# A change to a kernel

A Trainium2 kernel in Tile for eight cores. Each change is traced through the code before it is run; then its result is given, and at the end why.

## The inputs

From the reference program:

~~~python
D_MODEL = 1024
BATCH = 1
SEQ = 256
DEPTH = 2
DEC_BATCH = 1
DEC_SEQ = 1024
PAST_LEN = 128
N_MIXERS = 2
N_ATTN_LAYERS = (DEPTH + 1) // 2
N_CONV_LAYERS = DEPTH // 2
HEAD_DIM = 64
N_HEADS = D_MODEL // HEAD_DIM
N_KV_HEADS = 4
GROUP = N_HEADS // N_KV_HEADS
Q_DIM = N_HEADS * HEAD_DIM
KV_DIM = N_KV_HEADS * HEAD_DIM
QKV_DIM = Q_DIM + 2 * KV_DIM
Q_BLOCK = 128
GRID_W = 64
ROPE_AXIS_DIM = HEAD_DIM // 2
ROPE_THETA = 10000.0
CONV_WIDTH = 31
CONV_PAD = CONV_WIDTH // 2
FFN_DIM = ((8 * D_MODEL + 3 * 256 - 1) // (3 * 256)) * 256
RMS_EPS = 1e-6
LN_EPS = 1e-5
kernel_name = "hybrid_axial_gqa_conformer_encoder"
_first_inputs = setup_float32
_narrow_inputs = setup_float32
~~~

The reference program's inputs, by name, type and shape, before any split over the cores:

~~~text
x_prompt: bfloat16 [1, 256, 1024]
x_sample: bfloat16 [1, 1024, 1024]
attn_norm_g: bfloat16 [1, 1024]
w_qkv: bfloat16 [1, 1024, 1536]
q_norm_g: bfloat16 [1, 64]
k_norm_g: bfloat16 [1, 64]
w_o: bfloat16 [1, 1024, 1024]
conv_norm_g: bfloat16 [1, 1024]
conv_w_in: bfloat16 [1, 1024, 2048]
conv_b_in: bfloat16 [1, 2048]
dw_w: bfloat16 [1, 31, 1024]
dw_b: bfloat16 [1, 1024]
conv_ln_g: bfloat16 [1, 1024]
conv_ln_b: bfloat16 [1, 1024]
conv_w_out: bfloat16 [1, 1024, 1024]
conv_b_out: bfloat16 [1, 1024]
ffn_norm_g: bfloat16 [2, 1024]
w_gate: bfloat16 [2, 1024, 2816]
w_up: bfloat16 [2, 1024, 2816]
w_down: bfloat16 [2, 2816, 1024]
final_norm_g: bfloat16 [1024]
~~~

## The kernel

This version passes the check below. Parts that the changes do not touch are left out, as marked.

~~~python
from contextlib import ExitStack
import ml_dtypes
import numpy as np
import concourse.bass as bass
import concourse.tile as tile
from concourse import mybir
BF = mybir.dt.bfloat16
F32 = mybir.dt.float32
F16 = mybir.dt.float16
F32R = mybir.dt.float32r
A = mybir.AluOpType
AF = mybir.ActivationFunctionType
AX = mybir.AxisListType
ALL = ("core_a", "core_b", "hbm")
NS, NP, T = 128, 32, 160
FF = 2816
NF = FF // 128
WS = 160
NI, NE = 98, 62
WP = 64
W = WS + WP
RING = 26
def input_shard_spec():
    return {"x_prompt": (None, ALL, None), "x_sample": (None, ALL, None)}
def _rope_table():
    inv = (np.float32(10000.0) ** (-np.arange(0, 32, 2, dtype=np.float32) / np.float32(32))).astype(np.float32)
    out = np.zeros((8, 128, 2, T), np.float32)
    d = np.arange(128) % 64
    for r in range(8):
        loc = np.concatenate([np.arange(15, 113), np.arange(15), np.arange(113, 128)])
        tok = np.concatenate([128 * r + loc, 32 * r + np.arange(NP)])
        row = (tok // 64).astype(np.float32)
        col = (tok % 64).astype(np.float32)
        for p in range(128):
            a = (row if d[p] < 32 else col) * inv[d[p] % 16]
            out[r, p, 0] = np.cos(a)
            out[r, p, 1] = np.sin(a)
    return out
def _consts():
# ... lines 40 to 44 left out
    for m in range(128):
        if m % 32 < 16:
            c[m + 16, 3, m] = -1.0
        else:
            c[m - 16, 3, m] = 1.0
    for s in range(4):
# ... lines 51 to 54 left out
    return c
def bc(ap, n, axis=1):
    v = ap.unsqueeze(axis)
    shp = list(v.shape)
    shp[axis] = n
    return v.broadcast_to(shp)
def kernel(tc, ins, outs):
    nc = tc.nc
    PE, DVE, ACT, POOL = nc.tensor, nc.vector, nc.scalar, nc.gpsimd
    wq_d = ins["w_qkv"][0]
    grp = [list(range(8))]
    rope_d = nc.inline_tensor(_rope_table().reshape(8, 128, 2 * T), name="rope_tab")
    const_d = nc.inline_tensor(_consts().reshape(128, 640).astype(ml_dtypes.bfloat16), name="const_tab")
    with ExitStack() as es:
        P = es.enter_context(tc.sbuf_pool(name="persist", bufs=1))
        WT = es.enter_context(tc.sbuf_pool(name="wts", bufs=1))
        PS = es.enter_context(tc.psum_pool(name="psum", bufs=8))
        at = ExitStack()
        AP_ = at.enter_context(tc.sbuf_pool(name="attn", bufs=1))
        AW = at.enter_context(tc.sbuf_pool(name="attnw", bufs=2))
        def bank():
            return PS.tile([128, 512], F32, name="bk", tag="bk", bufs=8)
        def wblk(src, c0, k0=0, nk=8, gate=None):
            t = WT.tile([128, 8, 256], BF, name="wb", tag="wb", bufs=RING)
            if gate is not None:
                DVE.tensor_copy(t[0:1, 0, 0:1], gate)
            for a, b in ((0, nk // 2), (nk // 2, nk)):
                nc.sync.dma_start(
                    out=t[:, a:b, :],
                    in_=src[128 * (k0 + a) : 128 * (k0 + b), c0 : c0 + 256].rearrange("(k p) c -> p k c", p=128),
                )
            return t
        warm = AP_.tile([128, 512], BF, name="warm")
        DVE.memset(warm[:], 0.0)
        ACT.preload_act_table_set("natural_log_exp_and_others")
        wb_ = bank()
        for _ in range(10):
            PE.matmul(wb_[:], warm[:, 0:128], warm[:], start=True, stop=True)
        xs = AP_.tile([128, 1024], BF, name="xs")
        xp = AP_.tile([32, 1024], BF, name="xp")
        cst = P.tile([128, 640], BF, name="cst")
        vrA = AP_.tile([16, 128], BF, name="vrA")
        vrB = AP_.tile([96, 128], BF, name="vrB")
        DVE.memset(vrA[:], 0.0)
        DVE.memset(vrB[:], 0.0)
        nc.sync.dma_start(out=xs[0:98, :], in_=ins["x_sample"][0, 15:113, :])
        nc.scalar.dma_start(out=cst[:], in_=const_d[:, :])
        nc.sync.dma_start(out=xs[98:113, :], in_=ins["x_sample"][0, 0:15, :])
        nc.scalar.dma_start(out=xp[:], in_=ins["x_prompt"][0])
        nc.sync.dma_start(out=xs[113:128, :], in_=ins["x_sample"][0, 113:128, :])
        nc.sync.dma_start(out=vrA[0:8, :], in_=ins["attn_norm_g"][0].rearrange("(n c) -> n c", c=128))
        for i, nm in enumerate(("q_norm_g", "k_norm_g")):
            nc.scalar.dma_start(
                out=vrA[8 + i : 9 + i, :].rearrange("p (h c) -> p h c", h=2), in_=bc(ins[nm][0:1, :], 2)
            )
        wk_ = wblk(wq_d, 1024)
        wv_ = wblk(wq_d, 1280)
        wq = [wblk(wq_d, 256 * i) for i in range(4)]
        pid_p = nc.gpsimd.partition_id()
        rope = AP_.tile([128, 2, T], F32, name="rope")
        POOL.dma_start(out=rope[:], in_=rope_d[bass.ds(pid_p, 1), :, :].rearrange("r p (a t) -> (r p) a t", a=2))
        VR = {"ag": 0, "q_norm_g": 8, "k_norm_g": 9}
        dwr = AP_.tile([32, 1024], BF, name="dwr")
        def late_loads():
            r0 = 0
            for nm, ap in (
                ("fg0", ins["ffn_norm_g"][0]),
                ("fg1", ins["ffn_norm_g"][1]),
                ("cg", ins["conv_norm_g"][0]),
                ("bin", ins["conv_b_in"][0]),
                ("dwb", ins["dw_b"][0]),
                ("lng", ins["conv_ln_g"][0]),
                ("lnb", ins["conv_ln_b"][0]),
                ("bo", ins["conv_b_out"][0]),
                ("fin", ins["final_norm_g"]),
            ):
                n = ap.shape[0] // 128
                POOL.dma_start(out=vrB[r0 : r0 + n, :], in_=ap.rearrange("(n c) -> n c", c=128))
                VR[nm] = 16 + r0
                r0 += n
            POOL.dma_start(out=dwr[0:31, :], in_=ins["dw_w"][0])
        ident = cst[:, 0:128]
        ones = cst[:, 128:256]
        blk1 = cst[:, 256:384]
        rotT = cst[:, 384:512]
        sel = cst[:, 512:544]
        rep32 = cst[:, 576:608]
        def ffn_weights(li, gate=None):
            g, u = [], []
            for i in range(11):
                g.append(wblk(ins["w_gate"][li], 256 * i, gate=gate if i == 4 else None))
                u.append(wblk(ins["w_up"][li], 256 * i))
            d = [[wblk(ins["w_down"][li], 256 * i, k0, min(8, NF - k0)) for k0 in (0, 8, 16)] for i in range(4)]
            return g, u, d
        onesm = P.tile([128, 128], BF, name="onesm")
        DVE.memset(onesm[:], 1.0 / 1024)
        eps6 = P.tile([128, 2], F32, name="eps6")
        DVE.memset(eps6[:, 0:1], 1e-6)
        DVE.memset(eps6[:, 1:2], 1e-5)
        rs = AP_.tile([128, 2], F32, name="rs")
        DVE.memset(rs[:], 1.0)
        VA = AP_.tile([128, 8, 4, 65], BF, name="VA")
        VAp = AP_.tile([128, 2, 4, 65], BF, name="VAp")
        vl = AP_.tile([128, 2, 4, 65], BF, name="vl")
        DVE.memset(vl[:, :, :, 64:65], 1.0)
        x = P.tile([128, 8, T], F32, name="x")
        xg = P.tile([128, 8, T], BF, name="xg")
        sq = P.tile([128, 8, T], BF, name="sq")
        xn = AP_.tile([128, 8, T], F16, name="xn")
        junk = AP_.tile([128, 1024], BF, name="junk")
        junk2 = AP_.tile([32, 1024], BF, name="junk2")
        vec = P.tile([128, 112], F32, name="vec")
        vt = bank()
        ACT.activation(junk[:], xs[:], AF.Square, accum_out=rs[:, 0:1])
        DVE.scalar_tensor_tensor(junk2[:], xp[:], 1.0, xp[:], A.mult, A.mult, accum_out=rs[0:32, 1:2])
        def V(nm, i=0, n=1):
            return vec[:, VR[nm] + i : VR[nm] + i + n]
        tvs = []
        for hf in range(2):
            tv = bank()[:].bitcast(BF)[:, 0 : 4 * T].rearrange("p (c t) -> p c t", t=T)
            for c in range(4):
                cc = 4 * hf + c
                PE.transpose(tv[:, c, 0:NS], xs[:, 128 * cc : 128 * cc + 128], ident)
                PE.transpose(tv[:, c, NS:T], xp[:, 128 * cc : 128 * cc + 128], cst[0:32, 0:32])
            tvs.append(tv)
        PE.transpose(vt[:].bitcast(BF)[:, 0:16], vrA[:], cst[0:16, 0:16])
        DVE.tensor_copy(vec[:, 0:16], vt[:].bitcast(BF)[:, 0:16])
        for c in range(8):
            tv = tvs[c // 4][:, c % 4, :]
            if c % 2:
                ACT.activation(xn[:, c, :], tv, AF.Copy, scale=V("ag", c))
            else:
                DVE.tensor_scalar(xn[:, c, :], tv, V("ag", c), None, A.mult)
        em = AP_.tile([128, 2], F32, name="em")
        E = AP_.tile([128, T], F32R, name="E")
        DVE.tensor_scalar(em[:], rs[:], 64e-6 / 1024, 64e-12, A.mult, A.add)
        DVE.tensor_scalar(E[:], cst[:, 544:576].unsqueeze(1).broadcast_to([128, 5, 32]), 0.0, None, A.mult)
        DVE.tensor_scalar(E[:, 0:NS], ident, em[:, 0:1], None, A.mult)
        DVE.tensor_scalar(E[0:32, NS:T], cst[0:32, 0:32], em[0:32, 1:2], None, A.mult)
        ACT.activation(rs[:], rs[:], AF.Ln, bias=eps6[:, 0:1], scale=1.0 / 1024)
        ACT.activation(rs[:], rs[:], AF.Exp, scale=-0.5)
        cosq = AP_.tile([128, T], F32, name="cosq")
        sinq = AP_.tile([128, T], F32, name="sinq")
        cosk = AP_.tile([128, T], F32, name="cosk")
        rq = AP_.tile([128, 128], F32R, name="rq")
        rk = AP_.tile([128, 128], F32R, name="rk")
        blkr = AP_.tile([128, 128], F32R, name="blkr")
        onesr = AP_.tile([128, 128], F32R, name="onesr")
        POOL.tensor_copy(blkr[:], blk1)
        POOL.tensor_copy(onesr[:], ones)
        POOL.tensor_scalar(rk[:], rotT, V("k_norm_g"), None, A.mult)
        POOL.tensor_scalar(cosk[:], rope[:, 0, :], V("k_norm_g"), None, A.mult)
        POOL.tensor_scalar(rq[:], rotT, V("q_norm_g"), None, A.mult)
        POOL.tensor_scalar(cosq[:], rope[:, 0, :], V("q_norm_g"), 0.125, A.mult, A.mult)
        POOL.tensor_scalar(sinq[:], rope[:, 1, :], 0.125, None, A.mult)
        def x_resid():
            for hf in range(2):
                ACT.copy(x[:, 4 * hf : 4 * hf + 4, :], tvs[hf])
        cur_set = ["natural_log_exp_and_others"]
        def preload(nm):
            if cur_set[0] != nm:
                ACT.preload_act_table_set(nm)
                cur_set[0] = nm
        def rstd_from(ms, out, eps_ap, scale=1.0 / 1024):
            preload("natural_log_exp_and_others")
            ACT.activation(out, ms, AF.Ln, bias=eps_ap, scale=scale)
            ACT.activation(out, out, AF.Exp, scale=-0.5)
        def qk_unit(wb, tabs, out3):
            cosg, sing, rot = tabs
            pv = bank()[:, 0 : 2 * T].rearrange("p (c t) -> p c t", t=T)
            for i in range(2):
                for k in range(8):
                    PE.matmul(pv[:, i, :], wb[:, k, 128 * i : 128 * i + 128], xn[:, k, :], start=(k == 0), stop=(k == 7))
            yield
            s2 = AW.tile([128, 2, T], F32R, name="s2", tag="s2")
            ACT.activation(s2[:], pv, AF.Square)
            mv = bank()[:, 0 : 2 * T].rearrange("p (c t) -> p c t", t=T)
            PE.matmul(mv, onesr[:], bc(E[:], 2), start=True, stop=False)
            PE.matmul(mv, blkr[:], s2[:], start=False, stop=True)
            tt = AW.tile([128, 2, T], F32, name="tt", tag="tt")
            ACT.activation(tt[:], mv, AF.Ln, scale=1.0 / 64)
            ACT.activation(tt[:], tt[:], AF.Exp, scale=-0.5)
            qf = AW.tile([128, 2, T], F32R, name="qf", tag="qf")
            DVE.tensor_tensor(qf[:], pv, tt[:], A.mult)
            yield
            rv = bank()[:, 0 : 2 * T].rearrange("p (c t) -> p c t", t=T)
            PE.matmul(rv, rot[:], qf[:], start=True, stop=True)
            t1 = AW.tile([128, 2, T], F32, name="t1", tag="t1")
            POOL.tensor_tensor(t1[:], qf[:], bc(cosg[:], 2), A.mult)
            t2 = AW.tile([128, 2, T], F32, name="t2", tag="t2")
            DVE.tensor_tensor(t2[:], rv, bc(sing, 2), A.mult)
            DVE.tensor_tensor(out3, t1[:], t2[:], A.add)
        w4 = P.tile([128, 32, 8], BF, name="w4")
        dwT = AP_.tile([128, 8, 32], BF, name="dwT")
        POOL.memset(dwT[:], 0.0)
        def prep_vecs():
            vtb = bank()
            PE.transpose(vtb[:].bitcast(BF)[:, 0:96], vrB[:], cst[0:96, 0:96])
            DVE.tensor_copy(vec[:, 16:112], vtb[:].bitcast(BF)[:, 0:96])
            dtb = bank()[:].bitcast(BF)[:, 0:256].rearrange("p (c t) -> p c t", t=32)
            for c in range(8):
                PE.transpose(dtb[:, c, 0:31], dwr[0:31, 128 * c : 128 * c + 128], cst[0:31, 0:31])
            ACT.copy(dwT[:, :, 0:31], dtb[:, :, 0:31])
            w4v = w4[:].rearrange("p (c j) k -> p j c k", j=4)
            for j in range(4):
                for sh in range(4):
                    POOL.tensor_copy(
                        w4v[32 * sh : 32 * sh + 32, j, :, :],
                        dwT[32 * j : 32 * j + 32].rearrange("p c (k s) -> p s c k", s=4)[:, sh],
                    )
        kloc = AP_.tile([128, 2, T], F16, name="kloc")
        KT = AP_.tile([128, 8, 2, T], F16, name="KT")
        KX = AP_.tile([128, 8, 2, T], F16, name="KX")
        VP = AP_.tile([32, 8, 4, 65], BF, name="VP")
        QT = AP_.tile([128, 8, T], F16, name="QT")
        with tc.collective(replica_groups=grp, shared_outs=[KT[:], VA[:], VP[:]], sems=3) as cc:
            k_sem, v_sem, p_sem = cc.sems
            ku = qk_unit(wk_, (cosk, rope[:, 1, :], rk), kloc[:])
            next(ku)
            x_resid()
            pv = bank()
            for k in range(8):
                PE.matmul(pv[:, 0:256], xn[:, k, 0:NS], wv_[:, k, :], start=(k == 0), stop=(k == 7))
            next(ku)
            pv2 = bank()
            for k in range(8):
                PE.matmul(pv2[0:32, 0:256], xn[:, k, NS:T], wv_[:, k, :], start=(k == 0), stop=(k == 7))
            for _ in ku:
                pass
            cc.remote_dma_broadcast_einops(KT[:], kloc[:], remote_sem=k_sem, repeat="R p c t -> S p R c t")
            ACT.activation(vl[:, 0, :, 0:64], pv[:, 0:256].rearrange("p (k d) -> p k d", d=64), AF.Copy, scale=rs[:, 0:1])
            ACT.activation(
                vl[0:32, 1, :, 0:64], pv2[0:32, 0:256].rearrange("p (k d) -> p k d", d=64), AF.Copy, scale=rs[0:32, 1:2]
            )
            cc.remote_dma_broadcast_einops(VA[:], vl[:, 0], remote_sem=v_sem, repeat="R p c t -> S p R c t")
            cc.remote_dma_broadcast_einops(VP[:], vl[0:32, 1], remote_sem=p_sem, repeat="R p c t -> S p R c t")
            wo = [wblk(ins["w_o"][0], 256 * i, gate=kloc[0:1, 0, 0:1] if i == 0 else None) for i in range(4)]
            late_loads()
            qu = [qk_unit(wq[u], (cosq, sinq[:], rq), QT[:, 2 * u : 2 * u + 2, :]) for u in range(4)]
            for st in range(3 + 2):
                for u in range(4):
                    if 0 <= st - u // 2 < 3:
                        next(qu[u], None)
            prep_vecs()
            cc.wait_inc(k_sem, 16, acquire=[KT[:]])
            cc.wait_inc(v_sem, 16, acquire=[VA[:]])
            cc.wait_inc(p_sem, 16, acquire=[VP[:]])
        def kx(eng, pr, j):
            eng(KX[64 * j : 64 * j + 64, :, pr, :], KT[64 - 64 * j : 128 - 64 * j, :, pr, :])
        KTp = AP_.tile([128, 2, 8, NP], F16, name="KTp")
        KXp = AP_.tile([128, 2, 8, NP], F16, name="KXp")
        QTp = AP_.tile([128, 8, NP], F16, name="QTp")
        def prompt_copies(c):
            if c == 0:
                POOL.tensor_copy(QTp[:], QT[:, :, NS:T])
            if c in (1, 2):
                dst, src = ((KTp, KT), (KXp, KX))[c - 1]
                POOL.tensor_copy(dst[:], src[:, :, :, NS:T].rearrange("p r c t -> p c r t"))
            if c < 4:
                for R in (2 * c, 2 * c + 1):
                    POOL.tensor_copy(VAp[32 * (R % 4) : 32 * (R % 4) + 32, R // 4, :, :], VP[:, R, :, :])
        def Ks(kv, j):
            return KT if kv % 2 == j else KX
        OT = P.tile([128, 8, T], BF, name="OT")
        Ds, PTs = {}, {}
        def pass1(c):
            kv = c // 2
            nmh = AW.tile([128, 2, 2], F32, name="nmh", tag="nmh", bufs=4)
            for half in range(2):
                S = [bank(), bank()]
                for j in range(2):
                    PE.matmul(
                        S[j][:],
                        QT[64 * j : 64 * j + 64, c, 0:NS],
                        Ks(kv, j)[64 * j : 64 * j + 64, 4 * half : 4 * half + 4, kv // 2, 0:NS],
                        start=True,
                        stop=True,
                    )
                for j in range(2):
                    DVE.tensor_reduce(nmh[:, half, j : j + 1], S[j][:], AX.X, A.max, negate=True)
                yield
            D = AW.tile([128, 128], BF, name="D", tag="D", bufs=4)
            nm = AW.tile([128, 2], F32, name="nm", tag="nm", bufs=4)
            DVE.tensor_tensor(nm[:], nmh[:, 0, :], nmh[:, 1, :], A.min)
            for j in range(2):
                for h in range(2):
                    hs = slice(64 * h, 64 * h + 64)
                    POOL.tensor_tensor(
                        D[64 * j : 64 * j + 64, hs], ident[hs, hs], nm[hs, j : j + 1].broadcast_to([64, 64]), A.mult
                    )
            Ds[c] = D
        def pass2(c):
            kv = c // 2
            D = Ds[c]
            PT = AW.tile([128, 2, 8, 128], BF, name="PT", tag="PT", bufs=3)
            PTs[c] = PT
            for half in range(2):
                S = [bank(), bank()]
# ... lines 353 to 374 left out
        def av(c):
            kv = c // 2
            ob = bank()
            for j in range(2):
                for kb in range(8):
                    PE.matmul(
                        ob[:, 65 * j : 65 * j + 65],
                        PTs[c][:, j, kb, :],
                        VA[:, kb, kv, :],
                        start=(kb == 0),
                        stop=(kb == 7),
                    )
            obv = ob[:, 0:130].rearrange("p (h d) -> p h d", d=65)
            rc = AW.tile([128, 2, 1], F32, name="rc", tag="rc")
            DVE.reciprocal(rc[:], obv[:, :, 64:65])
            otok = AW.tile([128, 2, 64], BF, name="otok", tag="otok")
            for j in range(2):
                ACT.activation(otok[:, j, :], obv[:, j, 0:64], AF.Copy, scale=rc[:, j, :])
            yield
            tb = bank()[:].bitcast(BF)[:, 0:128]
            PE.transpose(tb, otok[:], ident)
            ACT.copy(OT[:, c, 0:NS], tb)
        NMp = AP_.tile([128, 4], F32, name="NMp")
        Dp = AP_.tile([128, 4, 128], BF, name="Dp")
        def prompt1():
            for hf in range(2):
                Sp = bank()
                for kk in range(2):
                    kv = 2 * hf + kk
                    for j in range(2):
                        PE.matmul(
                            Sp[64 * j : 64 * j + 64, 256 * kk : 256 * kk + 256],
                            QTp[64 * j : 64 * j + 64, 2 * kv : 2 * kv + 2, :],
                            (KTp if kv % 2 == j else KXp)[64 * j : 64 * j + 64, kv // 2, :, :],
                            start=True,
                            stop=True,
                        )
                DVE.tensor_reduce(
                    NMp[:, 2 * hf : 2 * hf + 2], Sp[:].rearrange("p (k t) -> p k t", t=256), AX.X, A.max, negate=True
                )
            POOL.tensor_tensor(Dp[:], bc(ident, 4), NMp[:].unsqueeze(2).broadcast_to([128, 4, 128]), A.mult)
        PTp = AP_.tile([128, 2, 4, 2, 64], BF, name="PTp")
        optok = AP_.tile([128, 4, 64], BF, name="optok")
        def prompt2():
            S = [bank(), bank()]
            for j in range(2):
                PE.matmul(
# ... lines 422 to 424 left out
                    start=True,
                    stop=False,
                )
            for kv in range(4):
                for b in range(2):
                    for j in range(2):
                        PE.matmul(
                            S[j][:, 256 * b + 64 * kv : 256 * b + 64 * kv + 64],
                            (KTp if kv % 2 == j else KXp)[64 * j : 64 * j + 64, kv // 2, 4 * b : 4 * b + 4, :],
                            QTp[64 * j : 64 * j + 64, 2 * kv : 2 * kv + 2, :],
                            start=False,
                            stop=(kv == 3 and b == 1),
                        )
            for j in range(2):
                ACT.activation(
                    PTp[:, :, :, j, :].rearrange("p b k q -> p (b k) q"),
                    S[j][:].rearrange("p (m q) -> p m q", q=64),
                    AF.Exp,
                )
        def prompt_av():
# ... lines 445 to 451 left out
            rc = AP_.tile([128, 4, 1], F32, name="rcp")
            DVE.reciprocal(rc[:], obv[:, :, 64:65])
            DVE.tensor_tensor(optok[:], obv[:, :, 0:64], rc[:].broadcast_to([128, 4, 64]), A.mult)
            tb = bank()
            for kv in range(4):
                PE.transpose(tb[:].bitcast(BF)[0:64, 128 * kv : 128 * kv + 128], optok[:, kv, :], ident)
            tv = tb[:].bitcast(BF)[0:64, 0:512].rearrange("p (k j h q) -> p k j h q", k=4, j=2, h=2)
            OTv = OT[:].rearrange("p (k h) t -> p k h t", h=2)
            for j in range(2):
                (ACT.copy if j else DVE.tensor_copy)(OTv[64 * j : 64 * j + 64, :, :, NS:T], tv[:, :, j, :, :])
        ET = mybir.EngineType
        with tc.manual_schedule(engines={ET.PE, ET.Activation, ET.DVE, ET.Pool}):
            kx(DVE.tensor_copy, 0, 1)
            kx(ACT.copy, 0, 0)
            kx(POOL.tensor_copy, 1, 1)
            kx(ACT.copy, 1, 0)
            for c in range(2):
                for _ in pass1(c):
                    pass
            avs = {}
            for c in range(8):
                g1 = pass1(c + 2) if c < 6 else iter(())
                g2 = pass2(c)
                next(g1, None)
                next(g2, None)
                if c > 1:
                    next(avs[c - 2], None)
                next(g1, None)
                next(g2, None)
                next(g1, None)
                if c > 0:
                    avs[c - 1] = av(c - 1)
                    next(avs[c - 1])
                prompt_copies(c)
                if c == 4:
                    prompt1()
                if c == 5:
                    prompt2()
                if c == 6:
                    prompt_av()
            avs[7] = av(7)
            next(avs[7])
            next(avs[6], None)
            next(avs[7], None)
        at.close()
        CP = es.enter_context(tc.sbuf_pool(name="conv", bufs=1, reuse_waits="tile"))
        FW = es.enter_context(tc.sbuf_pool(name="ffnw", bufs=2, reuse_waits="tile"))
        hT = CP.tile([128, NF, T], BF, name="hT")
        Wd = CP.tile([128, 32, 8, 32], BF, name="Wd", tag="Wd")
        U4 = CP.tile([128, 4, 8, W], BF, name="U4", tag="U4")
        ub_ = CP.tile([128, 8, W], BF, name="ubuf")
        ue = CP.tile([128, 2, 4, NE], BF, name="ue")
        EV = CP.tile([128, 2, 10, 4, NE], BF, name="EV")
        def resid_evac(pv, o0, n, lo, nt, gname):
            xv = x[:, o0 : o0 + n, lo : lo + nt]
            DVE.tensor_tensor(xv, pv, xv, A.add)
            if gname is not None:
                DVE.tensor_tensor(xg[:, o0 : o0 + n, lo : lo + nt], xv, bc(V(gname, o0, n), nt, 2), A.mult)
            ACT.activation(sq[:, o0 : o0 + n, lo : lo + nt], xv, AF.Square)
        def proj_resid(nk, lhs, rhs, gname, lo=0, nt=T):
            per = 512 // nt
# ... lines 513 to 525 left out
        def norm_rstd(nm):
            ms = bank()
            for c in range(8):
                PE.matmul(ms[:, 0:T], ones, sq[:, c, :], start=(c == 0), stop=(c == 7))
            r = P.tile([128, T], F32, name=nm)
            rstd_from(ms[:, 0:T], r[:], eps6[:, 0:1])
            return r
        def ffn_up(gb, ub, r):
            def mm(out, blks, ff, ks):
                for k in ks:
                    PE.matmul(
                        out,
                        blks[ff // 2][:, k, 128 * (ff % 2) : 128 * (ff % 2) + 128],
                        xg[:, k, :],
                        start=(k == 0),
                        stop=(k == 7),
                    )
            def evac(gv, uv, f0, n):
                tg = FW.tile([128, 3, T], F32, name="tg", tag="tg")
                sg = FW.tile([128, 3, T], BF, name="sg", tag="sg")
                tu = FW.tile([128, 3, T], BF, name="tu", tag="tu")
                DVE.tensor_tensor(tg[:, 0:n, :], gv, bc(r[:], n), A.mult)
                ACT.activation(sg[:, 0:n, :], tg[:, 0:n, :], AF.Silu)
                DVE.tensor_tensor(tu[:, 0:n, :], uv, bc(r[:], n), A.mult)
                DVE.tensor_tensor(hT[:, f0 : f0 + n, :], sg[:, 0:n, :], tu[:, 0:n, :], A.mult)
            S = [[bank(), bank()] for _ in range(3)]
# ... lines 552 to 559 left out
            for f0 in range(3, NF, 3):
                n = min(3, NF - f0)
                S = [bank(), bank()]
# ... lines 563 to 568 left out
        def down_lhs(db):
            return lambda k, o: db[o // 2][k // 8][:, k % 8, 128 * (o % 2) : 128 * (o % 2) + 128]
        with tc.manual_schedule(engines={ET.PE, ET.Activation, ET.DVE, ET.Pool}):
            def wo_mm(out, o, ks):
                for k in ks:
                    PE.matmul(
                        out, wo[o // 2][:, k, 128 * (o % 2) : 128 * (o % 2) + 128], OT[:, k, :], start=(k == 0), stop=(k == 7)
                    )
# ... lines 577 to 603 left out
            def conv_in(out, c, gi, lo, n):
                wt = ci[2 * (c // 2) + gi]
                for k in range(8):
                    PE.matmul(
                        out, wt[:, k, 128 * (c % 2) : 128 * (c % 2) + 128], xg[:, k, lo : lo + n], start=(k == 0), stop=(k == 7)
                    )
            def glu_tt(pb, c0, nc_, lo, n):
                tag = FW.tile([128, nc_, 2, n], F32, name="tag", tag="tag%d" % n)
# ... lines 612 to 618 left out
                for i in range(nc_):
                    th = FW.tile([128, n], F32, name="th", tag="th%d" % n, bufs=6)
# ... lines 621 to 623 left out
            def glu_out(g, dst):
                tag, ths, c0 = g
                for i, th in enumerate(ths):
                    DVE.scalar_tensor_tensor(dst(c0 + i), tag[:, i, 0, :], V("bin", c0 + i), th[:], A.add, A.mult)
            def u4_copies(hs):
                i = 0
                for j in range(4):
                    for sh in range(4):
# ... lines 632 to 639 left out
                        i += 1
            def halo(hf):
                hs = slice(4 * hf, 4 * hf + 4)
                left = EV[:, hf, bass.ds(pid, 1), :, :].rearrange("p r c t -> p (r c) t")
                right = EV[:, hf, bass.ds(pid + 2, 1), :, :].rearrange("p r c t -> p (r c) t")
                DVE.tensor_copy(ub_[:, hs, 0:15], left[:, :, 15:30])
                DVE.tensor_copy(ub_[:, hs, 143:158], right[:, :, 0:15])
                DVE.tensor_copy(ub_[:, hs, WS : WS + 15], left[:, :, 47:62])
                DVE.tensor_copy(ub_[:, hs, WS + 47 : WS + 62], right[:, :, 30:45])
            def a_mm(hf):
                pb = bank()
                for c in range(4):
                    for gi in range(2):
                        a = NE * (2 * c + gi)
                        conv_in(pb[:, a : a + NE], 4 * hf + c, gi, NI, NE)
                return pb
            def b_mm(c):
                pb = bank()
                for i in range(2):
                    for gi in range(2):
                        a = NI * (2 * i + gi)
                        conv_in(pb[:, a : a + NI], c + i, gi, 0, NI)
                return pb
            def u_edge(c):
                return ue[:, c // 4, c % 4, :]
            def u_int(c):
                return ub_[:, c, 30 : 30 + NI]
            def ub_edges(hf):
                hs = slice(4 * hf, 4 * hf + 4)
                for w0, e0, n in ((15, 0, 15), (128, 15, 15), (WS + 15, 30, 32)):
                    POOL.tensor_copy(ub_[:, hs, w0 : w0 + n], ue[:, hf, :, e0 : e0 + n])
            for c in range(8):
                POOL.tensor_scalar(x[:, c, :], x[:, c, :], V("bo", c), None, A.add)
            with tc.collective(replica_groups=grp, shared_outs=[EV[:]], sems=2) as cc:
                def send(hf):
                    cc.remote_dma_broadcast_einops(
                        EV[:, hf, 1:9, :, :], ue[:, hf], remote_sem=cc.sems[hf], repeat="R p c t -> S p R c t"
                    )
# ... lines 678 to 693 left out
                gb2 = glu_tt(b_mm(4), 4, 2, 0, NI)
                cc.wait_inc(cc.sems[0], 16, acquire=[EV[:, 0]])
                halo(0)
                u4_copies(slice(0, 4))
                gb3 = glu_tt(b_mm(6), 6, 2, 0, NI)
                glu_out(gb2, u_int)
                cc.wait_inc(cc.sems[1], 16, acquire=[EV[:, 1]])
                halo(1)
                u4_copies(slice(4, 6))
# ... lines 703 to 705 left out
            ND = WS + NP
            v = CP.tile([128, 8, T], BF, name="v")
            v2 = CP.tile([128, 8, T], BF, name="v2")
            z = CP.tile([128, 8, T], BF, name="z")
            musq = P.tile([128, T], F32, name="musq")
            var = P.tile([128, T], F32, name="var")
# ... lines 712 to 732 left out
            def stats(c0):
                for c in range(c0, c0 + 2):
                    for i, src in enumerate((v, v2)):
                        PE.matmul(st[i][:, 0:T], onesm[:], src[:, c, :], start=(c == 0), stop=(c == 7))
# ... lines 737 to 746 left out
            for c in range(0, 8, 2):
                d = FW.tile([128, 2, T], F32, name="d", tag="d", bufs=2)
# ... lines 749 to 758 left out
            def co_mm(out, o, k):
                PE.matmul(
                    out, co[o // 2][:, k, 128 * (o % 2) : 128 * (o % 2) + 128], z[:, k, :], start=(k == 0), stop=(k == 7)
                )
            def co_evac(pv, o0, n):
                for lo, m, t0 in ((0, 98, 15), (98, 15, 0), (113, 47, 113)):
                    xv = x[:, o0 : o0 + n, lo : lo + m]
                    DVE.tensor_tensor(xv, pv[:, :, t0 : t0 + m], xv, A.add)
                xv = x[:, o0 : o0 + n, :]
                DVE.tensor_tensor(xg[:, o0 : o0 + n, :], xv, bc(V("fg1", o0, n), T, 2), A.mult)
                ACT.activation(sq[:, o0 : o0 + n, :], xv, AF.Square)
# ... lines 770 to 782 left out
            EYs = (CP.tile([128, 8, 1024], BF, name="EYI", tag="Wd"), CP.tile([128, 8, 1024], BF, name="EYE", tag="U4"))
            rt = P.tile([128, 2], F32, name="rt")
            yo = CP.tile([128, 2, 1024], BF, name="yo")
            regs = ((0, NI), (NI, NE))
            with tc.collective(replica_groups=grp, shared_outs=[EYs[0][:], EYs[1][:]], sems=2) as cc:
# ... lines 788 to 801 left out
                for ri in range(2):
                    cc.wait_inc(cc.sems[ri], 16, acquire=[EYs[ri][:]])
            so = outs[1][0].rearrange("(r p) f -> p r f", p=128)
            po = outs[0][0].rearrange("(r p) f -> p r f", p=32)
# ... lines 806 to 811 left out
~~~

## The check

Each version is built for the chip and then run in the instruction-level simulator with its race detector on. The run must end, and the outputs must be finite and agree with the reference within bounds. A version can fail by a data race, a semaphore race, a deadlock, NaN or inf, wrong values, a read of memory that it has not written, or a refusal by the build. The simulator fills memory that was never written with NaN and refuses most reads of bytes that still belong to an earlier tile. Tile gives a tile its slot at its first write; tiles of one tag take their slots in the order in which the code first writes them, while other ready work may be reordered; a deadlock over slots is found when the kernel is built.

## Change 1, to the kernel above

~~~diff
--- before.py
+++ after.py
@@ -20,6 +20,7 @@
 WP = 64
 W = WS + WP
 RING = 26
+WARM0 = 8
 def input_shard_spec():
     return {"x_prompt": (None, ALL, None), "x_sample": (None, ALL, None)}
 def _rope_table():
@@ -84,37 +85,30 @@
                     in_=src[128 * (k0 + a) : 128 * (k0 + b), c0 : c0 + 256].rearrange("(k p) c -> p k c", p=128),
                 )
             return t
-        warm = AP_.tile([128, 512], BF, name="warm")
-        DVE.memset(warm[:], 0.0)
-        ACT.preload_act_table_set("natural_log_exp_and_others")
-        wb_ = bank()
-        for _ in range(10):
-            PE.matmul(wb_[:], warm[:, 0:128], warm[:], start=True, stop=True)
+        ET = mybir.EngineType
+        VR = {"ag": 0, "q_norm_g": 8, "k_norm_g": 9}
         xs = AP_.tile([128, 1024], BF, name="xs")
         xp = AP_.tile([32, 1024], BF, name="xp")
         cst = P.tile([128, 640], BF, name="cst")
         vrA = AP_.tile([16, 128], BF, name="vrA")
         vrB = AP_.tile([96, 128], BF, name="vrB")
-        DVE.memset(vrA[:], 0.0)
-        DVE.memset(vrB[:], 0.0)
+        dwr = AP_.tile([32, 1024], BF, name="dwr")
         nc.sync.dma_start(out=xs[0:98, :], in_=ins["x_sample"][0, 15:113, :])
+        nc.scalar.dma_start(out=vrA[0:8, :], in_=ins["attn_norm_g"][0].rearrange("(n c) -> n c", c=128))
+        nc.sync.dma_start(out=xs[98:113, :], in_=ins["x_sample"][0, 0:15, :])
         nc.scalar.dma_start(out=cst[:], in_=const_d[:, :])
-        nc.sync.dma_start(out=xs[98:113, :], in_=ins["x_sample"][0, 0:15, :])
-        nc.scalar.dma_start(out=xp[:], in_=ins["x_prompt"][0])
         nc.sync.dma_start(out=xs[113:128, :], in_=ins["x_sample"][0, 113:128, :])
-        nc.sync.dma_start(out=vrA[0:8, :], in_=ins["attn_norm_g"][0].rearrange("(n c) -> n c", c=128))
         for i, nm in enumerate(("q_norm_g", "k_norm_g")):
             nc.scalar.dma_start(
                 out=vrA[8 + i : 9 + i, :].rearrange("p (h c) -> p h c", h=2), in_=bc(ins[nm][0:1, :], 2)
             )
+        nc.sync.dma_start(out=xp[:], in_=ins["x_prompt"][0])
         wk_ = wblk(wq_d, 1024)
         wv_ = wblk(wq_d, 1280)
         wq = [wblk(wq_d, 256 * i) for i in range(4)]
         pid_p = nc.gpsimd.partition_id()
         rope = AP_.tile([128, 2, T], F32, name="rope")
         POOL.dma_start(out=rope[:], in_=rope_d[bass.ds(pid_p, 1), :, :].rearrange("r p (a t) -> (r p) a t", a=2))
-        VR = {"ag": 0, "q_norm_g": 8, "k_norm_g": 9}
-        dwr = AP_.tile([32, 1024], BF, name="dwr")
         def late_loads():
             r0 = 0
             for nm, ap in (
@@ -129,10 +123,10 @@
                 ("fin", ins["final_norm_g"]),
             ):
                 n = ap.shape[0] // 128
-                POOL.dma_start(out=vrB[r0 : r0 + n, :], in_=ap.rearrange("(n c) -> n c", c=128))
+                nc.sync.dma_start(out=vrB[r0 : r0 + n, :], in_=ap.rearrange("(n c) -> n c", c=128))
                 VR[nm] = 16 + r0
                 r0 += n
-            POOL.dma_start(out=dwr[0:31, :], in_=ins["dw_w"][0])
+            nc.sync.dma_start(out=dwr[0:31, :], in_=ins["dw_w"][0])
         ident = cst[:, 0:128]
         ones = cst[:, 128:256]
         blk1 = cst[:, 256:384]
@@ -147,16 +141,12 @@
             d = [[wblk(ins["w_down"][li], 256 * i, k0, min(8, NF - k0)) for k0 in (0, 8, 16)] for i in range(4)]
             return g, u, d
         onesm = P.tile([128, 128], BF, name="onesm")
-        DVE.memset(onesm[:], 1.0 / 1024)
         eps6 = P.tile([128, 2], F32, name="eps6")
-        DVE.memset(eps6[:, 0:1], 1e-6)
-        DVE.memset(eps6[:, 1:2], 1e-5)
         rs = AP_.tile([128, 2], F32, name="rs")
-        DVE.memset(rs[:], 1.0)
         VA = AP_.tile([128, 8, 4, 65], BF, name="VA")
         VAp = AP_.tile([128, 2, 4, 65], BF, name="VAp")
         vl = AP_.tile([128, 2, 4, 65], BF, name="vl")
-        DVE.memset(vl[:, :, :, 64:65], 1.0)
+        warm = AP_.tile([128, 512], BF, name="warm")
         x = P.tile([128, 8, T], F32, name="x")
         xg = P.tile([128, 8, T], BF, name="xg")
         sq = P.tile([128, 8, T], BF, name="sq")
@@ -164,53 +154,19 @@
         junk = AP_.tile([128, 1024], BF, name="junk")
         junk2 = AP_.tile([32, 1024], BF, name="junk2")
         vec = P.tile([128, 112], F32, name="vec")
-        vt = bank()
-        ACT.activation(junk[:], xs[:], AF.Square, accum_out=rs[:, 0:1])
-        DVE.scalar_tensor_tensor(junk2[:], xp[:], 1.0, xp[:], A.mult, A.mult, accum_out=rs[0:32, 1:2])
+        em = AP_.tile([128, 2], F32, name="em")
+        E = AP_.tile([128, T], F32R, name="E")
+        rq = AP_.tile([128, 128], F32R, name="rq")
+        rk = AP_.tile([128, 128], F32R, name="rk")
+        dq = AP_.tile([128, 128], F32R, name="dq")
+        dk = AP_.tile([128, 128], F32R, name="dk")
+        blkr = AP_.tile([128, 128], F32R, name="blkr")
+        onesr = AP_.tile([128, 128], F32R, name="onesr")
+        w4 = P.tile([128, 32, 8], BF, name="w4")
+        dwT = AP_.tile([128, 8, 32], BF, name="dwT")
+        cur_set = ["natural_log_exp_and_others"]
         def V(nm, i=0, n=1):
             return vec[:, VR[nm] + i : VR[nm] + i + n]
-        tvs = []
-        for hf in range(2):
-            tv = bank()[:].bitcast(BF)[:, 0 : 4 * T].rearrange("p (c t) -> p c t", t=T)
-            for c in range(4):
-                cc = 4 * hf + c
-                PE.transpose(tv[:, c, 0:NS], xs[:, 128 * cc : 128 * cc + 128], ident)
-                PE.transpose(tv[:, c, NS:T], xp[:, 128 * cc : 128 * cc + 128], cst[0:32, 0:32])
-            tvs.append(tv)
-        PE.transpose(vt[:].bitcast(BF)[:, 0:16], vrA[:], cst[0:16, 0:16])
-        DVE.tensor_copy(vec[:, 0:16], vt[:].bitcast(BF)[:, 0:16])
-        for c in range(8):
-            tv = tvs[c // 4][:, c % 4, :]
-            if c % 2:
-                ACT.activation(xn[:, c, :], tv, AF.Copy, scale=V("ag", c))
-            else:
-                DVE.tensor_scalar(xn[:, c, :], tv, V("ag", c), None, A.mult)
-        em = AP_.tile([128, 2], F32, name="em")
-        E = AP_.tile([128, T], F32R, name="E")
-        DVE.tensor_scalar(em[:], rs[:], 64e-6 / 1024, 64e-12, A.mult, A.add)
-        DVE.tensor_scalar(E[:], cst[:, 544:576].unsqueeze(1).broadcast_to([128, 5, 32]), 0.0, None, A.mult)
-        DVE.tensor_scalar(E[:, 0:NS], ident, em[:, 0:1], None, A.mult)
-        DVE.tensor_scalar(E[0:32, NS:T], cst[0:32, 0:32], em[0:32, 1:2], None, A.mult)
-        ACT.activation(rs[:], rs[:], AF.Ln, bias=eps6[:, 0:1], scale=1.0 / 1024)
-        ACT.activation(rs[:], rs[:], AF.Exp, scale=-0.5)
-        cosq = AP_.tile([128, T], F32, name="cosq")
-        sinq = AP_.tile([128, T], F32, name="sinq")
-        cosk = AP_.tile([128, T], F32, name="cosk")
-        rq = AP_.tile([128, 128], F32R, name="rq")
-        rk = AP_.tile([128, 128], F32R, name="rk")
-        blkr = AP_.tile([128, 128], F32R, name="blkr")
-        onesr = AP_.tile([128, 128], F32R, name="onesr")
-        POOL.tensor_copy(blkr[:], blk1)
-        POOL.tensor_copy(onesr[:], ones)
-        POOL.tensor_scalar(rk[:], rotT, V("k_norm_g"), None, A.mult)
-        POOL.tensor_scalar(cosk[:], rope[:, 0, :], V("k_norm_g"), None, A.mult)
-        POOL.tensor_scalar(rq[:], rotT, V("q_norm_g"), None, A.mult)
-        POOL.tensor_scalar(cosq[:], rope[:, 0, :], V("q_norm_g"), 0.125, A.mult, A.mult)
-        POOL.tensor_scalar(sinq[:], rope[:, 1, :], 0.125, None, A.mult)
-        def x_resid():
-            for hf in range(2):
-                ACT.copy(x[:, 4 * hf : 4 * hf + 4, :], tvs[hf])
-        cur_set = ["natural_log_exp_and_others"]
         def preload(nm):
             if cur_set[0] != nm:
                 ACT.preload_act_table_set(nm)
@@ -219,8 +175,7 @@
             preload("natural_log_exp_and_others")
             ACT.activation(out, ms, AF.Ln, bias=eps_ap, scale=scale)
             ACT.activation(out, out, AF.Exp, scale=-0.5)
-        def qk_unit(wb, tabs, out3):
-            cosg, sing, rot = tabs
+        def qk_unit(wb, dg, rot, out3):
             pv = bank()[:, 0 : 2 * T].rearrange("p (c t) -> p c t", t=T)
             for i in range(2):
                 for k in range(8):
@@ -228,25 +183,23 @@
             yield
             s2 = AW.tile([128, 2, T], F32R, name="s2", tag="s2")
             ACT.activation(s2[:], pv, AF.Square)
+            qc = AW.tile([128, 2, T], F32R, name="qc", tag="qc")
+            qs = AW.tile([128, 2, T], F32R, name="qs", tag="qs")
+            DVE.tensor_tensor(qc[:], pv, bc(rope[:, 0, :], 2), A.mult)
+            DVE.tensor_tensor(qs[:], pv, bc(rope[:, 1, :], 2), A.mult)
+            yield
             mv = bank()[:, 0 : 2 * T].rearrange("p (c t) -> p c t", t=T)
             PE.matmul(mv, onesr[:], bc(E[:], 2), start=True, stop=False)
             PE.matmul(mv, blkr[:], s2[:], start=False, stop=True)
+            rv = bank()[:, 0 : 2 * T].rearrange("p (c t) -> p c t", t=T)
+            PE.matmul(rv, dg[:], qc[:], start=True, stop=False)
+            PE.matmul(rv, rot[:], qs[:], start=False, stop=True)
             tt = AW.tile([128, 2, T], F32, name="tt", tag="tt")
             ACT.activation(tt[:], mv, AF.Ln, scale=1.0 / 64)
             ACT.activation(tt[:], tt[:], AF.Exp, scale=-0.5)
-            qf = AW.tile([128, 2, T], F32R, name="qf", tag="qf")
-            DVE.tensor_tensor(qf[:], pv, tt[:], A.mult)
             yield
-            rv = bank()[:, 0 : 2 * T].rearrange("p (c t) -> p c t", t=T)
-            PE.matmul(rv, rot[:], qf[:], start=True, stop=True)
-            t1 = AW.tile([128, 2, T], F32, name="t1", tag="t1")
-            POOL.tensor_tensor(t1[:], qf[:], bc(cosg[:], 2), A.mult)
-            t2 = AW.tile([128, 2, T], F32, name="t2", tag="t2")
-            DVE.tensor_tensor(t2[:], rv, bc(sing, 2), A.mult)
-            DVE.tensor_tensor(out3, t1[:], t2[:], A.add)
-        w4 = P.tile([128, 32, 8], BF, name="w4")
-        dwT = AP_.tile([128, 8, 32], BF, name="dwT")
-        POOL.memset(dwT[:], 0.0)
+            DVE.tensor_tensor(out3, rv, tt[:], A.mult)
+            yield
         def prep_vecs():
             vtb = bank()
             PE.transpose(vtb[:].bitcast(BF)[:, 0:96], vrB[:], cst[0:96, 0:96])
@@ -255,6 +208,7 @@
             for c in range(8):
                 PE.transpose(dtb[:, c, 0:31], dwr[0:31, 128 * c : 128 * c + 128], cst[0:31, 0:31])
             ACT.copy(dwT[:, :, 0:31], dtb[:, :, 0:31])
+        def prep_w4():
             w4v = w4[:].rearrange("p (c j) k -> p j c k", j=4)
             for j in range(4):
                 for sh in range(4):
@@ -267,38 +221,93 @@
         KX = AP_.tile([128, 8, 2, T], F16, name="KX")
         VP = AP_.tile([32, 8, 4, 65], BF, name="VP")
         QT = AP_.tile([128, 8, T], F16, name="QT")
-        with tc.collective(replica_groups=grp, shared_outs=[KT[:], VA[:], VP[:]], sems=3) as cc:
-            k_sem, v_sem, p_sem = cc.sems
-            ku = qk_unit(wk_, (cosk, rope[:, 1, :], rk), kloc[:])
-            next(ku)
-            x_resid()
-            pv = bank()
-            for k in range(8):
-                PE.matmul(pv[:, 0:256], xn[:, k, 0:NS], wv_[:, k, :], start=(k == 0), stop=(k == 7))
-            next(ku)
-            pv2 = bank()
-            for k in range(8):
-                PE.matmul(pv2[0:32, 0:256], xn[:, k, NS:T], wv_[:, k, :], start=(k == 0), stop=(k == 7))
-            for _ in ku:
-                pass
-            cc.remote_dma_broadcast_einops(KT[:], kloc[:], remote_sem=k_sem, repeat="R p c t -> S p R c t")
-            ACT.activation(vl[:, 0, :, 0:64], pv[:, 0:256].rearrange("p (k d) -> p k d", d=64), AF.Copy, scale=rs[:, 0:1])
-            ACT.activation(
-                vl[0:32, 1, :, 0:64], pv2[0:32, 0:256].rearrange("p (k d) -> p k d", d=64), AF.Copy, scale=rs[0:32, 1:2]
-            )
-            cc.remote_dma_broadcast_einops(VA[:], vl[:, 0], remote_sem=v_sem, repeat="R p c t -> S p R c t")
-            cc.remote_dma_broadcast_einops(VP[:], vl[0:32, 1], remote_sem=p_sem, repeat="R p c t -> S p R c t")
-            wo = [wblk(ins["w_o"][0], 256 * i, gate=kloc[0:1, 0, 0:1] if i == 0 else None) for i in range(4)]
-            late_loads()
-            qu = [qk_unit(wq[u], (cosq, sinq[:], rq), QT[:, 2 * u : 2 * u + 2, :]) for u in range(4)]
-            for st in range(3 + 2):
-                for u in range(4):
-                    if 0 <= st - u // 2 < 3:
-                        next(qu[u], None)
-            prep_vecs()
-            cc.wait_inc(k_sem, 16, acquire=[KT[:]])
-            cc.wait_inc(v_sem, 16, acquire=[VA[:]])
-            cc.wait_inc(p_sem, 16, acquire=[VP[:]])
+        with tc.manual_schedule(engines={ET.PE, ET.Activation, ET.DVE, ET.Pool}):
+            DVE.memset(warm[:], 0.0)
+            ACT.preload_act_table_set("natural_log_exp_and_others")
+            wb_ = bank()
+            for _ in range(WARM0):
+                PE.matmul(wb_[:], warm[:, 0:128], warm[:], start=True, stop=True)
+            DVE.memset(vrB[:], 0.0)
+            DVE.memset(onesm[:], 1.0 / 1024)
+            DVE.memset(eps6[:, 0:1], 1e-6)
+            DVE.memset(eps6[:, 1:2], 1e-5)
+            DVE.memset(rs[:], 1.0)
+            DVE.memset(vl[:, :, :, 64:65], 1.0)
+            POOL.memset(dwT[:], 0.0)
+            DVE.tensor_scalar(E[:], cst[:, 544:576].unsqueeze(1).broadcast_to([128, 5, 32]), 0.0, None, A.mult)
+            POOL.tensor_copy(blkr[:], blk1)
+            POOL.tensor_copy(onesr[:], ones)
+            vt = bank()
+            PE.transpose(vt[:].bitcast(BF)[:, 0:10], vrA[0:10, :], cst[0:10, 0:10])
+            DVE.tensor_copy(vec[:, 0:10], vt[:].bitcast(BF)[:, 0:10])
+            tvs = []
+            for hf in range(2):
+                tv = bank()[:].bitcast(BF)[:, 0 : 4 * T].rearrange("p (c t) -> p c t", t=T)
+                for c in range(4):
+                    cc_ = 4 * hf + c
+                    PE.transpose(tv[:, c, 0:NS], xs[:, 128 * cc_ : 128 * cc_ + 128], ident)
+                    PE.transpose(tv[:, c, NS:T], xp[:, 128 * cc_ : 128 * cc_ + 128], cst[0:32, 0:32])
+                tvs.append(tv)
+            for _ in range(4):
+                PE.matmul(wb_[:], warm[:, 0:128], warm[:], start=True, stop=True)
+            ACT.activation(junk[:], xs[:], AF.Square, accum_out=rs[:, 0:1])
+            for c in range(8):
+                tv = tvs[c // 4][:, c % 4, :]
+                if c in (3, 5, 7):
+                    ACT.activation(xn[:, c, :], tv, AF.Copy, scale=V("ag", c))
+                else:
+                    DVE.tensor_scalar(xn[:, c, :], tv, V("ag", c), None, A.mult)
+            ACT.activation(junk2[:], xp[:], AF.Square, accum_out=rs[0:32, 1:2])
+            DVE.tensor_scalar(dk[:], ident, V("k_norm_g"), None, A.mult)
+            DVE.tensor_scalar(rk[:], rotT, V("k_norm_g"), None, A.mult)
+            POOL.tensor_scalar(rq[:], rotT, V("q_norm_g"), 0.125, A.mult, A.mult)
+            POOL.tensor_scalar(dq[:], ident, V("q_norm_g"), 0.125, A.mult, A.mult)
+            DVE.tensor_scalar(em[:], rs[:], 64e-6 / 1024, 64e-12, A.mult, A.add)
+            DVE.tensor_scalar(E[:, 0:NS], ident, em[:, 0:1], None, A.mult)
+            DVE.tensor_scalar(E[0:32, NS:T], cst[0:32, 0:32], em[0:32, 1:2], None, A.mult)
+            ACT.activation(rs[:], rs[:], AF.Ln, bias=eps6[:, 0:1], scale=1.0 / 1024)
+            ACT.activation(rs[:], rs[:], AF.Exp, scale=-0.5)
+            ACT.copy(x[:, 0:4, :], tvs[0])
+            DVE.tensor_copy(x[:, 4:8, :], tvs[1])
+            with tc.collective(replica_groups=grp, shared_outs=[KT[:], VA[:], VP[:]], sems=3) as cc:
+                k_sem, v_sem, p_sem = cc.sems
+                ku = qk_unit(wk_, dk, rk, kloc[:])
+                qu = [qk_unit(wq[u], dq, rq, QT[:, 2 * u : 2 * u + 2, :]) for u in range(4)]
+                next(ku)
+                pv = bank()
+                for k in range(8):
+                    PE.matmul(pv[:, 0:256], xn[:, k, 0:NS], wv_[:, k, :], start=(k == 0), stop=(k == 7))
+                next(ku)
+                next(ku)
+                next(qu[0])
+                next(ku)
+                cc.remote_dma_broadcast_einops(KT[:], kloc[:], remote_sem=k_sem, repeat="R p c t -> S p R c t")
+                ACT.activation(
+                    vl[:, 0, :, 0:64], pv[:, 0:256].rearrange("p (k d) -> p k d", d=64), AF.Copy, scale=rs[:, 0:1]
+                )
+                cc.remote_dma_broadcast_einops(VA[:], vl[:, 0], remote_sem=v_sem, repeat="R p c t -> S p R c t")
+                wo = [wblk(ins["w_o"][0], 256 * i, gate=kloc[0:1, 0, 0:1] if i == 0 else None) for i in range(4)]
+                late_loads()
+                pv2 = bank()
+                for k in range(8):
+                    PE.matmul(pv2[0:32, 0:256], xn[:, k, NS:T], wv_[:, k, :], start=(k == 0), stop=(k == 7))
+                next(qu[0])
+                next(qu[1])
+                next(qu[0])
+                ACT.activation(
+                    vl[0:32, 1, :, 0:64], pv2[0:32, 0:256].rearrange("p (k d) -> p k d", d=64), AF.Copy, scale=rs[0:32, 1:2]
+                )
+                cc.remote_dma_broadcast_einops(VP[:], vl[0:32, 1], remote_sem=p_sem, repeat="R p c t -> S p R c t")
+                next(qu[0])
+                for u in (1, 2, 3):
+                    next(qu[u])
+                    if u < 3:
+                        next(qu[u + 1])
+                    next(qu[u])
+                    next(qu[u])
+                cc.wait_inc(k_sem, 16, acquire=[KT[:]])
+                cc.wait_inc(v_sem, 16, acquire=[VA[:]])
+                cc.wait_inc(p_sem, 16, acquire=[VP[:]])
         def kx(eng, pr, j):
             eng(KX[64 * j : 64 * j + 64, :, pr, :], KT[64 - 64 * j : 128 - 64 * j, :, pr, :])
         KTp = AP_.tile([128, 2, 8, NP], F16, name="KTp")
@@ -459,12 +468,9 @@
             OTv = OT[:].rearrange("p (k h) t -> p k h t", h=2)
             for j in range(2):
                 (ACT.copy if j else DVE.tensor_copy)(OTv[64 * j : 64 * j + 64, :, :, NS:T], tv[:, :, j, :, :])
-        ET = mybir.EngineType
         with tc.manual_schedule(engines={ET.PE, ET.Activation, ET.DVE, ET.Pool}):
             kx(DVE.tensor_copy, 0, 1)
-            kx(ACT.copy, 0, 0)
-            kx(POOL.tensor_copy, 1, 1)
-            kx(ACT.copy, 1, 0)
+            kx(POOL.tensor_copy, 0, 0)
             for c in range(2):
                 for _ in pass1(c):
                     pass
@@ -482,7 +488,14 @@
                 if c > 0:
                     avs[c - 1] = av(c - 1)
                     next(avs[c - 1])
+                if c == 1:
+                    kx(POOL.tensor_copy, 1, 1)
+                if c == 2:
+                    kx(POOL.tensor_copy, 1, 0)
+                    prep_vecs()
                 prompt_copies(c)
+                if c == 5:
+                    prep_w4()
                 if c == 4:
                     prompt1()
                 if c == 5:
~~~

### Trace

1. The hunks in order.
 - `WARM0 = 8` is added.
 - The loads are reordered. `warm`, the `vrA`/`vrB` memsets and the first `wb_` bank leave this place.
 - `late_loads` moves from `POOL` to `nc.sync`.
 - The constant memsets, the transposes, and the `xn`, `E` and `rs` work move into a `manual_schedule` block. `cosq`, `sinq` and `cosk` go, `dq` and `dk` come.
 - `qk_unit` is rewritten: tags `qc` and `qs` replace `qf`, `t1` and `t2`, and there are four yields.
 - `prep_vecs` splits into `prep_vecs` and `prep_w4`.
 - The collective, with three semaphores, now sits inside the manual block.
 - The four `kx` copies and both prep calls are spread over the attention loop.

2. `vrA` has lost its memset. Does anything read bytes that were never written? The DMAs write rows 0:8 and then rows 8 and 9. The only reader is `PE.transpose(vt[:].bitcast(BF)[:, 0:10], vrA[0:10, :], cst[0:10, 0:10])`, which takes rows 0 to 9 exactly. The copy fills `vec[:, 0:10]`. The uses are `V("ag", 0..7)`, column 8 and column 9, while columns 10 to 15 are in no `VR` range. The output is ten bf16 columns, an even run from an aligned start, so the Trainium skill's rule that a 2-byte transpose writes slots in pairs is met. Closed.

3. `vrB` is memset on DVE at the top of the block, and the sync loads of `late_loads` are traced later, so Tile has a write-after-write edge. The row counts are 8+8+8+16+8+8+8+8+8 = 80, within 96, and `vec` columns 16 to 95 are named. `dwr[0:31]` is loaded and `dwr[0:31]` is read. `VR` is filled when `late_loads()` is called, before any later `V(...)`. None of these loads casts or accumulates, so a sync queue is legal. Closed.

4. Is the new rotation the same mathematics? Formerly, out[m] = tt·(cos[m]·g[m]·q[m] + sin[m]·Σ rot[k,m]·g[k]·q[k]). Now `qc` = q·cos and `qs` = q·sin, with `dg` = ident·g and `rot` = rotT·g, and the result is multiplied by `tt`.
 - The sine is now taken at k instead of m. `_consts` pairs m with m±16 inside a 32-block, and `_rope_table` uses `d[p] < 32` and `d[p] % 16`. For m = 5 and k = 21 both give index 5 and the row axis; for m = 40 and k = 56 both give index 8 and the column axis. The sines are equal.
 - `tt` was applied at k before and at m now. It comes from `blkr`, a sum over a head's block, plus a token term, so k and m of one head share it, provided `blk1` is the per-head block; `_consts` is partly left out, but the old normalisation already rests on that.
 - The factor 0.125 is now in both `rq` and `dq`, and formerly was in `cosq` and `sinq`.
 The values agree apart from rounding.

5. Operands of the new unit. `DVE.tensor_tensor(qc[:], pv, bc(rope[:, 0, :], 2), A.mult)` has one PSUM input, and so has `DVE.tensor_tensor(out3, rv, tt[:], A.mult)`. That satisfies the Trainium skill's limit of one PSUM tensor for a Vector instruction. `qc`, `qs`, `dk`, `dq`, `rk` and `rq` are all written as F32R by DVE or Pool. No Pool operand is in PSUM: `rotT`, `ident` and `V(...)` are SBUF. `mv` and `rv` are separate banks, each with `start=True` then `start=False`, so neither group clears the other's bits. N is 320, below 512. Closed.

6. Generator counts: each unit yields four times. `ku` gets next, next, next, then one more after `next(qu[0])`, so `kloc` is written before its broadcast is traced. `qu[0]` gets one, then one after `pv2`, one after `next(qu[1])`, and one after the VP send: four. `qu[1]` has one early and three in the loop; u=2 has one from the trip before and three; u=3 likewise. All of `QT` is written.

7. Can the eight banks jam under a fixed order? First writes run: `wb_` 1, `vt` 2, `tvs` 3 and 4, `ku` pv 5, V's `pv` 6, `ku` mv 7 and rv 8. Then `qu[0]` pv is the ninth and needs one of these free, such as `wb_`; its last four matmuls are earlier on PE. `pv2` is the tenth and needs one more, such as `vt`, already copied. `qu[1]` pv and `qu[0]` mv are eleventh and twelfth and need two more, such as both `tvs`; their last readers, the `x` copies on ACT and DVE, stand before the collective. The thirteenth, `qu[0]` rv, needs one more, such as `ku` pv, read by Square, `qc` and `qs` earlier. The fourteenth, `qu[1]` mv, needs one more, such as V's `pv`, read by the `vl` activation earlier. Every release precedes its claimant, and no engine waits on a later instruction of its own. The two-slot AW tags follow suit: `qu[1]`'s `s2` replaces that of `ku`, consumed by the earlier `mv` matmul.

8. `rs` and `vl`. `rs` is memset, then both Square accumulators write it, then `em` reads it, then Ln and Exp rewrite it. The second accumulator, `accum_out=rs[0:32, 1:2]`, is now ACT, in the same form as the first. `vl[:, 0]` is complete (columns 0:64 by ACT, 64 by memset) before the VA send; `vl[0:32, 1]` is written by ACT before the VP send and is disjoint from what VA reads.

9. Semaphores: `k_sem`, `v_sem` and `p_sem` each have one broadcast and one `wait_inc(..., 16)`, all at the end. Every core issues its three sends before its first wait on these three semaphores, so over them no core waits on a peer that waits on it. The later EV collective is also inside a manual block. The gate copy into the first `wo` tile is on DVE after the kloc write. Ring use is 6 + 4 of 26.

10. Are the spread `kx` copies late for a reader? Pair 0: `kx(0, 1)` and `kx(0, 0)` precede `pass1(0)`. Pair 1 is first read by `pass1(4)` in trip c=2, where kv=2: j=0 takes `KT` and j=1 takes `KX[64:128]`, written by `kx(1, 1)` at the end of trip 1. `KX[0:64]` of pair 1 is needed at kv=3, from `pass1(6)` in trip 4; `kx(1, 0)` is in trip 2. `prompt_copies(2)` reads all of `KX` and stands after `kx(1, 0)` in the same trip. `pass2` is partly left out, but it starts on each c after the `pass1` of that c. Closed.

11. `prep_vecs` in trip 2 takes two banks, each evacuated in the same call. `ob` of `av(1)` has had its reciprocal and scale reads issued, and `pass1`'s banks were reduced. `prep_w4` in trip 5 reads `dwT` after ACT filled taps 0:31 and Pool's memset gave tap 31. All of it is traced before `at.close()`.

12. Space: three 640-byte tables and 2 × 3 × 1280 bytes leave; 2 × 2 × 1280 and two 512-byte tiles arrive. Use falls.

13. Forecast: no fault is found. The riskiest new access is the read of pair 1 of `KX` by `pass1(4)`, closed by `if c == 1: kx(POOL.tensor_copy, 1, 1)`. What remains is the builder's handling of this collective in a manual block. A pass is expected.

Verdict before the run: it passes the check (chance of passing: 84 in 100).

### Result

The version passed the check.

## Why change 1 passed

A near version read memory that it had not written, or went out of bounds:

~~~text
concourse.bass_interp.WorkerFailure: Worker process crashed during simulation: 3 (exit code 1), 5 (exit code 1), 6 (exit code 1), 7 (exit code 1), 8 (exit code 1)
Worker 3 raised RuntimeError: Attempt to read data for sbuf tensor KX_171 (id: 45) accessed memory that's partially uninitialized
(The other workers' errors are in this exception's `raised`, and on stderr.)
~~~

From that version to this one:

~~~diff
--- before.py
+++ after.py
@@ -489,5 +489,4 @@
                     avs[c - 1] = av(c - 1)
                     next(avs[c - 1])
-                prompt_copies(c)
                 if c == 1:
                     kx(POOL.tensor_copy, 1, 1)
@@ -495,4 +494,5 @@
                     kx(POOL.tensor_copy, 1, 0)
                     prep_vecs()
+                prompt_copies(c)
                 if c == 5:
                     prep_w4()
~~~

The place most easily broken is the second pair of `KX`, now filled inside the attention loop. The original kernel made all four `kx` copies before the loop. This change leaves pair 0 there, puts `kx(POOL.tensor_copy, 1, 1)` in trip 1 and `kx(POOL.tensor_copy, 1, 0)` in trip 2. The latter writes `KX[0:64, :, 1, :]`.

In trip 2 `prompt_copies(2)` runs `POOL.tensor_copy(dst[:], src[:, :, :, NS:T]...)` with `src` being `KX`: all 128 partitions, both pairs, token columns 128 to 159. It needs that last copy first. In this version `prompt_copies(c)` stands after both `if` blocks, so program order on Pool and Tile's dependency put the write before the read.

The near version differs only in calling `prompt_copies(c)` before them. Its message names `KX_171` as "partially uninitialized". It names no instruction, but `prompt_copies(2)` is the only reader of `KX` that the differing lines move across a `kx` copy: partitions 0 to 63 of pair 1 were still unwritten, while `pass1(4)`, the other reader of pair 1 in that trip, takes `KX[64:128]`, filled in trip 1. The rule, that such a copy's read of unwritten SBUF memory is refused, comes from the check and the message. The order is in the code.

On a chip. No chip run of this version is shown, and a pass in the simulator leaves that open.

The trace in hindsight. Step 10 decided it: it set `prompt_copies(2)` after `kx(1, 0)` in the same trip, the order that the near version lacks. Step 13 instead named the `pass1(4)` read as riskiest; that read was safe in both versions.

False steps. Step 1: "The four kx copies ... are spread": two stay before the loop, two move into it. Step 7: "The fourteenth, qu[1] mv": the fourteenth bank is `qu[2]`'s `pv`; `qu[1]`'s `mv` is the fifteenth and needs one more free, such as `ku`'s `mv`, already read by Ln. The finding of no jam stands. Step 10: "reads all of KX": only token columns 128 to 159. Step 9: "before its first wait" takes `wait_inc` for a wait; it only declares the count, and the later readers of `KT`, `VA` and `VP` wait for it. Those readers stand after the three sends, so the finding of no deadlock over these three counts stands.

Steps 4 and 10 leaned on `_consts` and `pass2`, partly left out. The pass settles the doubt about the collective inside the manual block.

To carry over. When copies that fill a buffer are moved from before a loop into its trips, list every reader of that buffer per trip, side readers such as the prompt copies included, and check that the filling copy is written earlier in the same trip or before.
